# A change to a kernel

A Trainium2 kernel in raw Bass. Each change is traced through the code before it is run; then its result is given, and at the end why.

## The inputs

From the reference program:

~~~python
D_MODEL = 1024
BATCH = 1
SEQ = 1024
DEPTH = 2
DEC_BATCH = 8
DEC_SEQ = 4
PAST_LEN = 2048
PAGE_SIZE = 128
N_MIXERS = 2
N_MLA_LAYERS = (DEPTH + 1) // 2
N_RWKV_LAYERS = DEPTH // 2
N_META = 16
D_FF = 4 * D_MODEL
RMS_EPS = 1e-6
NEG_INF = -1e30
MLA_HEADS = 8
QK_NOPE = 128
QK_ROPE = 64
V_HEAD = 128
Q_LORA = 3 * D_MODEL // 8
KV_LORA = D_MODEL // 4
ROPE_THETA = 10000.0
ATTN_SCALE = (QK_NOPE + QK_ROPE) ** -0.5
Q_BLOCK = 128
RWKV_HEAD = 64
RWKV_HEADS = D_MODEL // RWKV_HEAD
DECAY_LORA = 64
AAA_LORA = 64
GATE_LORA = 128
GN_EPS = 64e-5
kernel_name = 'mla_rwkv7_hybrid_step'
~~~

The reference program's inputs, by name, type and shape:

~~~text
x_prompt: float32 [1, 1024, 1024]
x_sample: float32 [8, 4, 1024]
cache_kv_latent: float32 [1, 160, 128, 256]
cache_k_rope: float32 [1, 160, 128, 64]
state_wkv: float32 [1, 8, 16, 64, 64]
state_shift: float32 [1, 8, 1024]
page_table: int32 [8, 16]
meta_tokens: float32 [16, 1024]
norm_mix: float32 [2, 1024]
norm_ffn: float32 [2, 1024]
norm_final: float32 [1024]
mla_w_qkv_a: float32 [1, 1024, 704]
mla_q_a_norm: float32 [1, 384]
mla_kv_a_norm: float32 [1, 256]
mla_w_q_b: float32 [1, 384, 1536]
mla_w_kv_b: float32 [1, 256, 2048]
mla_w_o: float32 [1, 1024, 1024]
rwkv_mu: float32 [1, 6, 1024]
rwkv_w_r: float32 [1, 1024, 1024]
rwkv_w_k: float32 [1, 1024, 1024]
rwkv_w_v: float32 [1, 1024, 1024]
rwkv_w_o: float32 [1, 1024, 1024]
rwkv_decay_w0: float32 [1, 1024]
rwkv_decay_w1: float32 [1, 1024, 64]
rwkv_decay_w2: float32 [1, 64, 1024]
rwkv_a_w0: float32 [1, 1024]
rwkv_a_w1: float32 [1, 1024, 64]
rwkv_a_w2: float32 [1, 64, 1024]
rwkv_g_w1: float32 [1, 1024, 128]
rwkv_g_w2: float32 [1, 128, 1024]
rwkv_k_k: float32 [1, 1024]
rwkv_k_a: float32 [1, 1024]
rwkv_r_k: float32 [1, 16, 64]
rwkv_ln_w: float32 [1, 1024]
rwkv_ln_b: float32 [1, 1024]
ffn_w_up: float32 [2, 1024, 4096]
ffn_w_down: float32 [2, 4096, 1024]
~~~

## The kernel

This version passes the check below. Parts that the changes do not touch are left out, as marked.

~~~python
from contextlib import ExitStack
import concourse.bass as bass
from concourse import mybir
F32 = mybir.dt.float32
F32R = mybir.dt.float32r
I32 = mybir.dt.int32
ALU = mybir.AluOpType
ACT = mybir.ActivationFunctionType
AX = mybir.AxisListType.X
P = 128
D = 1024
KT = D // P
NMETA, SEQ = 16, 1024
NP = NMETA + SEQ
DB, DS = 8, 4
ND = DB * DS
T = NP + ND
PIECES = [(0, 384), (384, 384), (768, T - 768)]
NT = 9
TAIL = T - 8 * P
# ... lines 21 to 33 left out
RH, RN = 16, 64
# ... lines 35 to 73 left out
for at in FEED_AT:
# ... lines 75 to 91 left out
    at, out = 0, {}
# ... lines 93 to 97 left out
MIXTAB, NMIXTAB = columns(("restart", 8 * P), ("head_cols", 34), ("head_rows", D), ("below", P), ("upto", P), ("tail_below", TAIL), ("tail_upto", TAIL), ("siblings_16", 64), ("tail_restart", TAIL), ("odd_block", 2))
NEARLY = MIXTAB["below"][0]
class Tally:
# ... lines 101 to 104 left out
    def leave(self, reps, name="", ring=1):
        assert self.step % ring == 0
        assert self.n - self.start == self.step, f"{name} step is {self.n - self.start}"
        self.i, self.n = None, self.start + reps * self.step
    def value(self, back=0):
        v = self.n - back
        return v if self.i is None or not self.step else self.i * self.step + v
# ... lines 112 to 127 left out
    def wait_drained(self, back=0):
        self.eng.wait_ge(self.drained, self.filled.value(back))
class Beat:
    def __init__(self, sem, per=1, base=0):
        self.sem, self.per, self.base, self.tally = sem, per, base, None
    def wait(self, eng, chunk, n=None):
        value = chunk * self.per + (self.base + (self.per if n is None else n))
        if isinstance(value, int) and value <= 0:
            return
        eng.wait_ge(self.sem, value)
# ... lines 138 to 143 left out
class Lane:
    def __init__(self, eng, order):
        self.eng, self.order, self.last = eng, Tally(order), None
    def do(self, ins, tally=None):
        self.last = self.order if tally is None else tally
# ... lines 149 to 151 left out
def program(nc, A, O):
    ctx = ExitStack()
    with ctx:
# ... lines 155 to 169 left out
        BASE = 41700
        ARENA = BASE + NMIXTAB - NEARLY
# ... lines 172 to 175 left out
        def exact(name, first, *dims):
            assert first % 8 == 0
# ... lines 178 to 180 left out
        def tiles_of(layer, at):
# ... lines 182 to 186 left out
            wlo = {name: exact(f"wlo{name}_{layer}", at["w"][2 * n + 1], 4, P) for n, (name, _) in enumerate(SEVEN)}
            whi = {name: exact(f"whi{name}_{layer}", at["w"][2 * n], 4, P) for n, (name, _) in enumerate(SEVEN)}
            w2lo = {name: exact(f"wlo{name}_2{layer}", at["w_2"][2 * n + 1], 4, P) for n, (name, _) in enumerate(SEVEN)}
            w2hi = {name: exact(f"whi{name}_2{layer}", at["w_2"][2 * n], 4, P) for n, (name, _) in enumerate(SEVEN)}
            t_lo, t_hi = [[{name: exact(f"{part}{s}{name}_{layer}", at[part][s][n], 2, TS) for n, (_, name) in enumerate(SEVEN)}
                           for s in range(2)] for part in ("t_lo", "t_hi")]
            dn_hi, dn_lo = [[exact(f"{part}{layer}_{k}", first, D) for k, first in enumerate(at[part])] for part in ("dn_hi", "dn_lo")]
            u_hi, u_lo = [[exact(f"{part}{layer}_{p}", first, 4, PIECES[p][1]) for p, first in enumerate(at[part])] for part in ("u_hi", "u_lo")]
            return lo, hi, [wlo, w2lo], [whi, w2hi], t_lo, t_hi, dn_hi, dn_lo, u_hi, u_lo
        rounded = [tiles_of(layer, at) for layer, at in enumerate(FEED_AT)]
# ... lines 197 to 205 left out
        UP0 = BASE - KT * FG
        arena = sb("arena", [P, ARENA])
        class Carve:
            def __init__(self, at=0):
                self.at = at
            def __call__(self, *dims):
                n = 1
                for d in dims:
                    n *= d
                v = arena[:, self.at:self.at + n]
                self.at += n
                assert self.at <= ARENA, self.at
                if len(dims) == 1:
                    return v
                names = "abcde"[:len(dims)]
                pattern = f"p ({' '.join(names)}) -> p {' '.join(names)}"
                return v.rearrange(pattern, **{k: d for k, d in zip(names[1:], dims[1:])})
# ... lines 223 to 226 left out
        c = Carve()
        nT = c(KT, T)
        c_in = Carve(c.at)
        xin = c_in(NT, D)
        rows_in = c_in(D)
        m = Carve(c.at)
# ... lines 233 to 242 left out
        wa = Carve(m.at)(KT, 768)
        wa_end = m.at + KT * 768
        n2 = Carve()
        n2(NQ, KVL + ROPE)
        ctok_new = n2(KVL + ROPE)
        ctok = Carve(c.at + 5 * T)(NQ, KVL + ROPE)
        assert 2 * T <= NQ * (KVL + ROPE) <= 3 * T
        n3 = Carve(n2.at)
# ... lines 251 to 254 left out
        m2 = Carve(m.at)
# ... lines 256 to 258 left out
        assert m2.at == HEADS_AT["q_hi"]
        m2(4, T)
        probs = [m2(NP), m2(NP), kraw[:, 0:NP]]
        assert wa_end <= m2.at == HEADS_AT["k2_hi"]
# ... lines 263 to 265 left out
        assert n3.at <= c.at
        n4 = Carve(n2.at)
# ... lines 268 to 272 left out
        assert n4.at <= c.at
        m3 = Carve(past_at)
        past = [m3(NPG, KVL + ROPE) for _ in range(3)]
        wv = Carve(c.at + KT * T + 512 + ND)(2, H, VH)
        assert 512 + ND + 2 * H * VH + 512 <= 3 * T
        olT = Carve(c.at + KT * T + 512 + ND + 2 * H * VH)(2, H, DB, DS)
        sd = [Carve(c.at + KT * T)(512 + ND), Carve()(512 + ND)]
        assert 512 + ND <= NQ * (KVL + ROPE)
        wo = [Carve(past_at + at * NPG * (KVL + ROPE))(n, D) for at, n in ((2, 3), (0, 5))]
        class Feed:
            def __init__(self, at, tiles):
                def tile(first, *dims):
                    return Carve(first)(*dims)
# ... lines 286 to 291 left out
                self.wlo32 = [{name: tile(at[w][2 * n + 1], 4, P) for n, (name, _) in enumerate(SEVEN)} for w in ("w", "w_2")]
                self.raw = tile(at["raw"], KT, FG)
                self.halves = [tile(at[raw], 4, 2, 2 * P) for raw in ("raw", "raw_2")]
                self.t32 = [{name: tile(at["t_lo"][s][n], 2, TS) for n, (_, name) in enumerate(SEVEN)} for s in range(2)]
                self.t_in = [[tile(at["t_lo"][s][0], 4, 2, TS), tile(at["t_lo"][s][4], 3, 2, TS)] for s in range(2)]
                self.base = tile(at["base"], 2, 4, TS)
                self.us = {slot: tile(at["us"][n], UPC) for n, slot in enumerate(U_STEADY)}
# ... lines 299 to 302 left out
                self.raw_dn = [tile(first, D) for first in at["dn_lo"]]
                self.raw_u = [tile(first, 4, w) for first, (_, w) in zip(at["u_lo"], PIECES)]
        space = [Feed(at, tiles) for at, tiles in zip(FEED_AT, rounded)]
        w_fin, fin = Carve(FEED_AT[1]["fin"])(D), Carve(FEED_AT[1]["fin"] + D)(NT, 8)
# ... lines 307 to 311 left out
        def raw_block(f, name, half=None):
            if half is None:
# ... lines 314 to 317 left out
        def shaped(tile, half):
            return tile if half is None else tile.rearrange("p (k e) n -> p k (e n)", k=2)
        def weight_tiles(f, half):
            n = 0 if half is None else half
            return f.whi[n], f.wlo[n], f.wlo32[n]
        g = Carve(c.at)
# ... lines 324 to 333 left out
        shift_out = stage[1][0:9, KT * P:KT * P + D]
        zT = nT
        zx = Carve()
        w_lora = zx(D)
# ... lines 338 to 342 left out
        assert zx.at <= c.at
        q = Carve(c.at + 2 * T)
        rc, kc, sw, pinc, pinv, cum, kk, kx = [q(8, P) for _ in range(8)]
        small = q(384)
        assert q.at <= c.at + 2 * T + KT * T
        wo2_23 = Carve(q.at)(2, D)
        AR.append(q(8, 2, P))
        wo2_456 = Carve(q.at)(3, D)
        P1, SA, XT = q(512), q(512), q(1024)
        X4, XW6 = q(512), q(512)
        w_gate = q(D)
        assert q.at <= BASE - KT * FG - KT * T
        lnw, lnb = q(D), q(D)
        w_lo_at = c.at + 2 * T + 2 * KT * T
        assert q.at <= w_lo_at
        q = Carve(w_lo_at)
        values_at = q.at
        TT, low_a, low_x, XD, XD32, XE32 = q(512), q(256), q(256), q(512), q(256), q(256)
        assert q.at - values_at >= 2 * D and q.at <= w_lo_at + KT * 256
        Sm, S = q(8, P), q(8, P)
        assert q.at <= w_lo_at + 2 * KT * 256
        q = Carve(w_lo_at + 2 * KT * 256)
        ma_0 = q(2048)
        assert q.at <= w_lo_at + 3 * KT * 256
        vt = [q(D), std[:, 0:D]]
        Btok = q(D)
        assert q.at == w_lo_at + 4 * KT * 256
        xe_at = q.at
        XE, DD = q(512), q(512)
        assert q.at - xe_at >= D and q.at <= w_lo_at + 4 * KT * 256 + KT * P
        prod = DD
        Ktok = q(D)
        Y = [q(D), q(D)]
        y = Y[0]
        bonus_rows = q(P)
        assert q.at <= BASE
        mix_late = Carve(BASE)(NMIXTAB - NEARLY)
# ... lines 380 to 396 left out
        def mixtab(rows, at, n):
            return mix_early[0:rows, at:at + n] if at < NEARLY else mix_late[0:rows, at - NEARLY:at - NEARLY + n]
        def mix(name, rows=P):
            at, n = MIXTAB[name]
            return mixtab(rows, at, n)
        gates_tail = std[0:TAIL, 0:D]
# ... lines 403 to 409 stand in the diff
        def by_pairs(t):
            return t.rearrange("p (m a) n -> p m a n", a=2)
        def of_pairs(t):
            return t.rearrange("p (a m) n -> p m a n", a=2)
        keys_4 = [arena[:, xe_at:xe_at + D], Y[1]]
        values_4 = [arena[:, values_at + i * D:values_at + (i + 1) * D] for i in range(2)]
        wo2_01 = Carve(c.at)(2, D)
        wo2 = [wo2_01[:, 0], wo2_01[:, 1], wo2_23[:, 0], wo2_23[:, 1]] + [wo2_456[:, j] for j in range(3)] + [w_gate]
        assert 2 * D <= 2 * T
# ... lines 419 to 421 left out
        yout = Carve()(NT, D)
        TILES = [(0, 1, 2), (3, 4, 5), (6, 7, 8)]
        meet_s = sem("all_engines_here")
        a_filled, a_drained = sem("a_filled"), sem("a_drained")
        v_filled, v_drained = sem("v_filled"), sem("v_drained")
        act_order, dve_order = sem("act_order"), sem("dve_order")
        mark = {}
# ... lines 429 to 476 left out
        coef_b, y_b, zt_b = Beat(sem("bonus_factors")), Beat(sem("outputs_ready")), Beat(sem("z_turned"))
# ... lines 478 to 485 left out
        yc_b, ysq_b, var_b, ystd_b, z_b = Beat(sem("centred")), Beat(sem("centred_squared")), Beat(sem("variances")), Beat(sem("deviations")), Beat(sem("z_ready"))
# ... lines 487 to 489 left out
        s_done, xt_tail_s, tok_s = sem("prompt_state_ready"), sem("tail_inverse_spread"), sem("tokens_by_sample")
# ... lines 491 to 495 left out
        v_d = nc.dram_tensor("v_scratch", (NT, P, D), F32).ap()
# ... lines 497 to 509 left out
        def _(pe):
            here = Tally(meet_s)
            ra = Fill(pe, BA, a_filled, a_drained)
            rv = Fill(pe, BV, v_filled, v_drained)
# ... lines 514 to 538 left out
            def added(layer, out_product, between=None, also=None):
                mark[f"feed_norm{layer}"] = []
                for q, (s, l) in enumerate(QUARTERS):
                    if q == 2 and between is not None:
                        between()
                    for k in range(KT):
# ... lines 545 to 548 left out
                        if q < 2 and also is not None:
# ... lines 550 to 565 left out
            def turn_tiles(tiles):
                for t in tiles:
                    w = P if t < 8 else TAIL
                    pe.wait_ge(tile_s[t], 32 if t == 0 else 16 if t < 3 else 48 if t < 6 else 64)
                    for half, ring in enumerate((ra, rv)):
# ... lines 571 to 752 left out
            def turn_pages(n, piece):
# ... lines 754 to 756 left out
                for k, d in enumerate(depth):
# ... lines 758 to 764 left out
            def score(b, n, piece, turned_at):
                ra.wait_drained(ra.filled.n - turned_at)
                for k, d in enumerate(depth):
# ... lines 768 to 771 left out
            def new_score(n):
                b = rv.bank()
                for k, d in enumerate(depth):
# ... lines 775 to 840 left out
            def product3(ring, weights, acts, n, w, lo_ready=None):
# ... lines 842 to 846 left out
                if lo_ready is not None:
# ... lines 848 to 914 left out
            def down_rest(layer, between):
                f = space[layer]
                wh_b[layer].wait(pe, NG + halves_n, 4)
                for p, (at, w) in enumerate(PIECES):
# ... lines 919 to 925 left out
            def feed(layer, between):
                up_group(layer, 0, FIRST, None)
                up_group(layer, 1, STEADY, FIRST)
                with pe.Fori(0, NG - 3) as i:
                    up_group(layer, i + 2, STEADY, STEADY)
                up_group(layer, NG - 1, STEADY, STEADY)
                to_act_b[layer].wait(pe, NG - 1)
                with pe.Fori(0, NDS) as i:
                    for u in range(4):
                        down_unit(layer, i, u)
                taken_b[layer].wait(pe, 4 * NDS - 1, Z_4 + 1)
                mark[f"last_adds{layer}"] = rv.filled.n
                down_rest(layer, between)
# ... lines 939 to 951 left out
            feed(0, norm_1)
# ... lines 953 to 984 left out
            def rates(c, w, half):
# ... lines 986 to 988 left out
                for k in range(4):
                    for z in range(2):
                        rows, ct = slice(z * RN, (z + 1) * RN), 4 * half + k
# ... lines 992 to 994 left out
            def sums_by_head(bank, w):
                for j in range(2):
                    at = MIXTAB["head_cols"][0] + 2 - 2 * j
                    for g in range(4):
                        ins = mm(bank[32 * g:32 * g + 32, 0:w], mixtab(P, at, 32), kx[:, 4 * j + g, 0:w], j == 0, j == 1)
# ... lines 1000 to 1003 left out
            def key_scales(c, w):
# ... lines 1005 to 1007 left out
                for k in range(4):
                    for z in range(2):
                        rows, ct = slice(z * RN, (z + 1) * RN), 4 * (k // 2) + 2 * z + k % 2
# ... lines 1011 to 1013 left out
            def on_halves(src, cts, right, n):
                pair = [rv.bank(ahead=1), rv.bank(free=True)][::-1]
                ends = []
                for j, ct in enumerate(cts):
                    for z in range(2):
                        rows = slice(z * RN, (z + 1) * RN)
# ... lines 1020 to 1028 left out
            def big(m, token_major, between=None):
                for blk in range(4):
                    hi, lo = w_hi[blk % 2], w_lo[blk % 2]
                    pe.wait_ge(wlo_s, 4 * m + blk + 1)
                    for p, (at, w) in enumerate(PIECES):
                        if between is not None:
# ... lines 1035 to 1037 left out
                        if token_major:
                            for tiles in [(3 * p, 3 * p + 1), (3 * p + 2,)] if p < 2 else [(6, 7), (8,)]:
                                b = ra.bank()
                                for u, t in enumerate(tiles):
# ... lines 1042 to 1106 left out
            def turn_z(c, w, out):
                z_b.wait(pe, c)
                for half in range(2):
                    b = ra.bank()
                    for k in range(4):
                        ct = 4 * half + k
                        ins = turn(b[:, k * w:(k + 1) * w], out[0:w, ct * P:(ct + 1) * P], w)
                    ra.done(ins)
            def tail_halves(src, cts, right, n):
# ... lines 1116 to 1118 left out
                for j, ct in enumerate(cts):
                    for z in range(2):
                        rows = slice(z * RN, (z + 1) * RN)
# ... lines 1122 to 1193 left out
            def chunk(c, par, nth, finish=True, prepare=True, wn=P):
                ar, v, ma = AR[par], vt[par], MA[par]
                def first_sums(d):
                    s_b.wait(pe, c)
                    b = ra.bank()
                    for k in range(4):
                        mm(b[:, k * P:(k + 1) * P], ar[:, 4 * d + k, 0, :], Sm[:, 4 * d + k, :], k == 0, False, True)
                    for j in range(8):
                        h = 8 * d + j
                        ins = mm(b[:, j * RN:(j + 1) * RN], NR[:, j * 2 * P:j * 2 * P + P],
                                 v[:, h * RN:(h + 1) * RN], False, j == 7, True)
                    ra.done(ins)
                def finals(d, taken, stated):
# ... lines 1207 to 1209 left out
                    for j in range(8):
                        ins = mm(b[:, j * RN:(j + 1) * RN], XT[:, j * P:(j + 1) * P],
                                 P1[:, j * RN:(j + 1) * RN], True, True)
# ... lines 1213 to 1224 left out
                    for k in range(4):
                        mm(b[:, k * P:(k + 1) * P], ar[:, 4 * d + k, 1, :], Sm[:, 4 * d + k, :], k == 0, False, True)
                    for j in range(8):
                        h = 8 * d + j
                        mm(b[:, j * RN:(j + 1) * RN], RR[:, j * P:(j + 1) * P], SA[:, j * RN:(j + 1) * RN], False, False, True)
                        ins = mm(b[:, j * RN:(j + 1) * RN], NR[:, j * 2 * P + P:j * 2 * P + 2 * P], v[:, h * RN:(h + 1) * RN],
# ... lines 1231 to 1266 left out
                finals(1, when(finish, lambda: turn_z(c - 1, P, Y[1 - par])), nothing)
# ... lines 1268 to 1276 left out
            halves_of = [slice(z * RN, (z + 1) * RN) for z in range(2)]
# ... lines 1278 to 1282 left out
            mark["tail_masked"] = rv.filled.n
            bonus_sums(c, w)
            bonus_at = ra.filled.n
            turn_b_k(c, w)
            mark["tail_tokens"] = ra.filled.n
            turn_bonus(w, bonus_at)
            def turn_state(state):
                b = ra.bank()
# ... lines 1291 to 1298 stand in the diff
            pe.wait_ge(s_done, 1)
            both = [ra.bank(ahead=1), ra.bank(free=True)][::-1]
            def seen_by(ct, n):
                cols = both[ct // 4][:, (ct % 4) * 2 * w:(ct % 4 + 1) * 2 * w]
                return cols.rearrange("p (a t) -> p a t", a=2)[:, :, seqs[n]]
            for ct in range(8):
                mm(seen_by(ct, 0), S[:, ct, :], ar[:, ct, :, seqs[0]], True, True)
            for n in range(DB):
                if n >= 6:
                    ra.wait_drained(DB - 1 - n)
                ends = []
                for ct in range(8):
                    for rows in halves_of:
                        ends.append(mm(seen_by(ct, n + 1)[rows], states[n][rows, turned_at_ct(ct), :], ar[rows, ct, :, seqs[n + 1]], True, True))
            ra.done(ends[7])
            ra.done(ends[15])
            mark["tail_seen"] = ra.filled.n
            gates(c, w)
            mark["tail_gates"] = rv.filled.n
            turn_z(7, P, Y[1])
            def tail_sums(half, u, others):
# ... lines 1320 to 1322 left out
                for j in range(8):
                    h = 8 * half + j
                    others(b[0:w, j * RN:(j + 1) * RN], h)
                    ins = mm(b[0:w, j * RN:(j + 1) * RN], NR_tail[0:w, (2 * h + u) * w:(2 * h + u + 1) * w], v[0:w, h * RN:(h + 1) * RN],
# ... lines 1327 to 1333 left out
            def solved():
                pe.wait_ge(xt_tail_s, 1)
                for half in range(2):
                    ra.wait_drained(1)
                    b = ra.bank()
                    for j in range(8):
                        h = 8 * half + j
                        ins = mm(b[0:w, j * RN:(j + 1) * RN], XT_tail[:, h * w:(h + 1) * w], P1_tail[0:w, h * RN:(h + 1) * RN], True, True)
                    ra.done(ins)
            def outputs():
                for half in range(2):
                    ra.wait_drained(1)
                    tail_sums(half, 1, lambda out, h: mm(out, RR_tail[0:w, h * w:(h + 1) * w], SA_tail[0:w, h * RN:(h + 1) * RN], False, False, True))
            def change(n):
                b = rv.bank()
                for ct in range(8):
                    for z, rows in enumerate(halves_of):
                        cols = slice((2 * ct + z) * RN, (2 * ct + z + 1) * RN)
                        out = b[rows, turned_at_ct(ct) * RN:(turned_at_ct(ct) + 1) * RN]
                        if n == 0:
                            mm(out, Btok[0:NMETA, cols], SA_tail[0:NMETA, cols], True, False)
                            ins = mm(out, Ktok[0:NMETA, cols], v[0:NMETA, cols], False, True)
                        else:
                            at = 32 * ((n - 1) % 4)
                            ins = mm(out, keys_4[(n - 1) // 4][at:at + 2 * DS, cols], values_4[(n - 1) // 4][at:at + 2 * DS, cols],
                                     True, True)
                rv.done(ins)
            mark["state_turns"] = []
            def turn_new(n):
                pe.wait_ge(snew_s, n + 1)
                turn_state(state_0 if n == 0 else states[n - 1])
                mark["state_turns"].append(ra.filled.n)
            def tail_between(n):
                if n == 0:
# ... lines 1368 to 1388 stand in the diff
            added(1, out_product_1, tail_turned, tail_between)
            mark["tiles"] = {}
            def turn_out(t):
                w = P if t < 8 else TAIL
                for half, ring in enumerate((ra, rv)):
                    b = ring.bank()
                    for k in range(4):
# ... lines 1396 to 1398 left out
            def final(n, k):
                group = {(1, KT - 1): 0, (2, 3): 1, (2, KT - 1): 2}.get((n, k))
                if group is None:
                    return
                if group == 0:
                    pe.wait_ge(v_drained, mark["last_adds1"] + KT)
                if group == 1:
                    pe.wait_ge(v_drained, mark["last_adds1"] + 2 * KT)
# ... lines 1407 to 1410 left out
            feed(1, final)
        @block.sync
        def _(sp):
# ... lines 1414 to 1503 left out
            def feed_weights(layer):
# ... lines 1505 to 1528 left out
                def store_first():
                    for n, (q, s) in enumerate(U_FIRST):
                        ust_b[layer].wait(sp, 0, n + 1)
                        put(0, q, s, q)
                def store_u(g, blocks=("22", "11", "21", "12")):
                    for n, q in enumerate(us_b[layer]):
# ... lines 1535 to 1538 left out
                def store_sums(g):
                    for n, name in enumerate(SUMS):
# ... lines 1541 to 1543 left out
                def token_blocks(g, s):
                    for k in range(2):
                        for n, (first, last) in enumerate(((0, 4), (4, 7))):
# ... lines 1547 to 1618 left out
            for p in range(2):
                sp.wait_ge(v_drained, mark["last_adds0"] + KT * (p + 1))
# ... lines 1621 to 1638 left out
            def load_r_k(c):
                load(rc, r_d[bass.ds(c, 1)].rearrange("a p k t -> p (a k) t"), rk_t)
                load(kc, k_d[bass.ds(c, 1)].rearrange("a p k t -> p (a k) t"), rk_t)
# ... lines 1642 to 1675 left out
            for dst, src in [(rc, r_d), (kc, k_d)]:
# ... lines 1677 to 1679 left out
            def load_state(n):
                src = A["state_wkv"][0, n].rearrange("(a h) v k -> a v h k", a=2)
                for a in range(2):
                    load(states[n][a * RN:(a + 1) * RN], src[a], st_t[n // 2])
            def by_sample(dst, first, rows):
                for n in range(DB):
                    at = 32 * (n % 4) + first
# ... lines 1687 to 1703 stand in the diff
            hidden = h_d.rearrange("p (k t) -> p k t", k=KT)
            load(hT[:, :, 0:TS], hidden[:, :, 0:TS], hid_t)
            gc_b.wait(sp, 8)
            load(wo2_01, w[:, 0:2, :], wo2_t)
            sp.wait_ge(a_drained, mark["tail_seen"])
            load(zT[:, :, 0:3 * P], z_d[:, :, 0:3 * P], Tally(z_back))
            sp.wait_ge(v_drained, mark["tail_gates"])
# ... lines 1711 to 1714 left out
            load(zT[:, :, 3 * P:7 * P], z_d[:, :, 3 * P:7 * P], Tally(z_rest))
            v_in[0].wait(sp, 4)
            y_b.wait(sp, 8)
# ... lines 1718 to 1735 left out
        def _(pool):
# ... lines 1737 to 1745 left out
            def feed(layer):
# ... lines 1747 to 1800 left out
            feed(0)
# ... lines 1802 to 1830 left out
            def scale_keys(c, w):
                rk_in.wait(pool, c)
                lane.do(pool.tensor_tensor(kk[:, :, 0:w], kc[:, :, 0:w], wide(R_KK, w), ALU.mult), kk_b.tally)
            def decay_r(c, par, w):
                dec_b.wait(pool, c)
                lane.do(pool.tensor_tensor(AR[par][:, :, 1, 0:w], rc[:, :, 0:w], pinc[:, :, 0:w], ALU.mult), r_b.tally)
            def bonus(c, w):
                bk_b.wait(pool, c)
                lane.do(pool.tensor_tensor(kx[:, :, 0:w], kx[:, :, 0:w], rc[:, :, 0:w], ALU.mult))
                lane.settle()
                lane.do(pool.tensor_tensor(kx[:, :, 0:w], kx[:, :, 0:w], wide(R_RK, w), ALU.mult), bonus_b.tally)
            def bonus_terms(c, par, w, out):
                coef_b.wait(pool, c)
                lane.do(pool.tensor_tensor(out[0:w, :].rearrange("p (h n) -> p h n", n=RN),
                                           vt[par][0:w].rearrange("p (h n) -> p h n", n=RN),
                                           coef[par][0:w, 0:RH].unsqueeze(2).broadcast_to([w, RH, RN]), ALU.mult))
# ... lines 1847 to 1859 left out
            def chunk(c, par, finish=True, prepare=True, wn=P):
# ... lines 1861 to 1865 left out
                if finish:
                    y_b.wait(pool, c - 1)
                    bonus_terms(c - 1, 1 - par, P, vt[1 - par])
                if finish:
                    group_norm(c - 1, P, Y[1 - par], vt[1 - par])
# ... lines 1871 to 1891 left out
            assert all(t.n == staged_n for t in stg_t)
# ... lines 1893 to 1902 left out
            y_b.wait(pool, 7)
            bonus_terms(7, 1, P, vt[1])
            group_norm(7, P, Y[1], vt[1])
            v_in[0].wait(pool, 4)
            bonus_terms(8, 0, TAIL, flat_sw)
            group_norm(8, TAIL, Y[0], flat_sw)
            def store_state(dst, state, n):
                pool.wait_ge(a_drained, mark["state_turns"][n])
                d = dst.rearrange("(a h) v k -> a v h k", a=2)
                for a in range(2):
                    pool.dma_start(d[a], state[a * RN:(a + 1) * RN]).then_inc(st_s2, 16)
            store_state(O["wkv_p"][0, 0], state_0, 0)
            for n in range(DB):
                store_state(O["wkv_s"][0, n], states[n], n + 1)
            feed(1)
            for t in range(NT):
                w = P if t < 8 else TAIL
                pool.wait_ge(fin_sq, 2 * t + 1)
                pool.tensor_scalar(fin[0:w, t, 2:3], fin[0:w, t, 0:1], 1.0 / D, EPS, ALU.mult, ALU.add).then_inc(fin_e, 1)
        @block.scalar
        def _(act):
# ... lines 1924 to 1927 left out
            def take(dst, rows, cols, view=None):
                b = ring.bank()[0:rows, 0:cols]
                lane.do(act.copy(dst, b if view is None else view(b)), ring.drained)
            def norm(src, scratch, n, adds=None):
                for i, (at, w) in enumerate(PIECES):
                    if adds is not None:
                        act.wait_ge(v_drained, adds + KT * (i + 1))
# ... lines 1935 to 1942 left out
            def take_tiles(tiles):
                for t in tiles:
                    w = P if t < 8 else TAIL
                    take(hT[:, 0:4, t * P:t * P + w], P, 4 * w, lambda b: b.rearrange("p (k w) -> p k w", k=4))
# ... lines 1947 to 1954 left out
            def take_queries(p):
                at, w = PIECES[p]
                for k in range(3):
                    take(cq[:, k, at:at + w], P, w)
# ... lines 1959 to 1961 left out
            act.wait_ge(v_drained, 3)
# ... lines 1963 to 1965 left out
            act.wait_ge(v_drained, 7)
# ... lines 1967 to 1971 left out
            act.wait_ge(v_drained, 10)
# ... lines 1973 to 1976 left out
            act.wait_ge(v_drained, mark["down"] + 9)
# ... lines 1978 to 1990 left out
            for t in range(NQ + 1):
                w = QT if t < NQ else ND
                take(ctok[0:w, t, :] if t < NQ else ctok_new[0:w, :], w, KVL + ROPE)
# ... lines 1994 to 2006 left out
            def two_heads(i, last):
                when, at = ("last", 0) if last else ("loop", i)
                for hh in range(2):
                    take(wukT, P, 2 * P)
# ... lines 2011 to 2016 left out
                    def turn(n_):
                        q = Q_ORDER[n_]
                        for j in range(0, q + 1, 4):
                            n = min(4, q + 1 - j)
                            take(pT[n_ // 2 % 2][0:QT, j:j + n, q % 2, :], QT, n * QT, lambda b: b.rearrange("p (j w) -> p j w", j=n))
                    for n, q in enumerate(Q_ORDER):
                        if n in ROWS_AT:
                            first = 4 * ROWS_AT.index(n)
                            rows = min(4, NQ - first)
                            take(vtok[0:QT, first * VH:(first + rows) * VH], QT, rows * VH)
# ... lines 2027 to 2050 left out
                    take(oT[:, bass.ds(i * 2 + hh, 1), low * QT:(low + 2) * QT], P, 2 * QT, lambda b: b.rearrange("p (a w) -> p a w", a=1))
# ... lines 2052 to 2064 left out
            def pages_out(piece):
                for k, d in enumerate((P, P, ROPE)):
                    take(cT[piece % 2][0:d, k, :], d, 512)
# ... lines 2068 to 2074 left out
            def probs_out():
                take(pTd[:, :, :], P, 512, lambda b: b.rearrange("p (n r) -> p n r", n=4))
                take(pTn[0:ND, :], ND, ND)
            def outputs_out(n):
                take(olT[:, :, :, n, :], P, 2 * ND, lambda b: b.rearrange("p (k h q) -> p k h q", k=2, h=H))
            for n in range(DB + 1):
# ... lines 2081 to 2085 left out
                if front:
                    pages_out(1)
                    pages_out(2)
                if back:
                    probs_out()
                if front:
                    pages_out(3)
# ... lines 2093 to 2099 stand in the diff
                    act.wait_ge(v_drained, adds + KT * q + ks[1])
                    at = l * TH + s * TS
                    lane.do(act.activation(f.sq_of[q][ks], hT[:, ks[0]:ks[1], at:at + TS], ACT.Square), sq_t)
                def deviations_at(q):
                    s, l = QUARTERS[q]
                    at = l * TH + s * TS
                    b = ring.bank()
                    lane.do(act.activation(std[:, at:at + TS], b[:, 0:TS], ACT.Sqrt, bias=eps[:, 0:1], scale=1.0 / D), ring.drained)
# ... lines 2108 to 2115 left out
                def round_weights(c, name, last_use, half=None):
# ... lines 2117 to 2120 left out
                    if summed is None:
# ... lines 2122 to 2136 left out
                def first_term(g, order, s, before):
                    prod_b[layer].wait(act, g, order.index((X_1, s)) + 1)
                    if before is not None:
# ... lines 2140 to 2150 left out
                            act.activation(f.us[q, s], f.us[q, s], ACT.Relu).then_inc(rect_b[layer].sem, 1)
                    for s in halves:
                        if q == "11":
                            to_act_b[layer].wait(act, g, nth(order, TO_ACT, X_2, s))
                        else:
                            rect_b[layer].wait(act, g, rectified[q, s])
                        act.activation(f.us[q, s], f.us[q, s], ACT.Square).then_inc(ust_b[layer].sem, 1)
# ... lines 2158 to 2172 stand in the diff
                for name in ("11", "T2", "T3", "T1"):
                    round_block(name, 0)
                wl_b[layer].wait(act, 0)
                squares_at(2)
                squares_at(3, (0, 4))
                deviations_at(2)
                squares_at(3, (4, 7))
                squares_at(3, (7, KT))
# ... lines 2181 to 2207 left out
                def group(g, before, own=None, half=None):
# ... lines 2209 to 2218 left out
                    if half is not None:
# ... lines 2220 to 2224 left out
                    if half is not None:
# ... lines 2226 to 2229 left out
                def round_half(c, half, last_use, g, s, after):
                    n = 0
                    for m, name in enumerate(("A11", "S3", "S2", "S1", "A12", "A22", "S4")):
# ... lines 2233 to 2260 left out
            feed(0)
            arrive(act, here)
            adds_at = mark["last_adds0"]
            def squares_at(p, ks):
                at, w = PIECES[p]
                act.wait_ge(v_drained, adds_at + KT * p + ks.stop)
                lane.do(act.activation(nT[:, ks, at:at + w], hT[:, ks, at:at + w], ACT.Square), sq_t)
            act.wait_ge(norm_s, norm_t.n)
            squares_at(0, slice(0, KT))
            squares_at(1, slice(0, KT))
            deviations_of(KT, 0)
            squares_at(2, slice(0, 4))
            squares_at(2, slice(4, KT))
# ... lines 2274 to 2293 left out
            for half in range(2):
                take(shift_out[:, half * 512:(half + 1) * 512], 9, 512)
# ... lines 2296 to 2300 left out
            def both_rates(c, w):
                for half in range(2):
                    for dst, row in ((sw, R_DW0), (rate, R_AW0)):
# ... lines 2304 to 2309 left out
                        if half == 1:
                            signal(act.drain(), sw_b if dst is sw else rate_b)
            def lora_columns(c, w):
                signal(act.copy(lc[:, 0:w], lora[:, bass.ds(c * P, w)]), lc_b)
            def square_keys(c, w):
                kk_b.wait(act, c)
                signal(act.activation(kx[:, :, 0:w], kk[:, :, 0:w], ACT.Square), sq_b)
# ... lines 2317 to 2347 left out
            def tokens(w):
                for dst in (Btok, Ktok):
                    for half in range(2):
                        take(dst[0:w, half * 512:(half + 1) * 512], w, 512)
            def bonus_out(w):
                take(bonus_rows[:, 0:w], P, w)
            def bonus_factors(par, w):
                take(coef[par][0:w, 0:RH].rearrange("p (j g z) -> p g j z", j=2, g=4), w, P,
                     lambda b: b.rearrange("p (g n) -> p g n", g=4)[:, :, 0:4].rearrange("p g (j z) -> p g j z", j=2))
                signal(act.drain(), coef_b)
# ... lines 2358 to 2389 left out
            def take_turned():
                take(XW6[0:64, :], 64, 512)
# ... lines 2392 to 2397 left out
            def key_factors(c, w):
# ... lines 2399 to 2401 left out
                for ct in range(8):
                    ins = act.activation(kx[:, ct, 0:w], rate[:, ct, 0:w], ACT.Identity, bias=ka1[:, ct:ct + 1],
# ... lines 2404 to 2412 left out
            def deviations(c, w):
                var_b.wait(act, c)
                signal(act.activation(var[0:w, :], var[0:w, :], ACT.Sqrt, bias=eps[0:w, 1:2], scale=1.0 / RN), ystd_b)
            def take_z(dst, w):
                for half in range(2):
                    take(dst[:, 4 * half:4 * half + 4, :], P, 4 * w, lambda b: b.rearrange("p (k w) -> p k w", k=4))
            def z_to_store(c):
                if not isinstance(c, int) or c > 0:
                    z_out.wait(act, c - 1)
                take_z(zbuf, P)
                signal(act.drain(), zt_b)
            def chunk(c, par, finish=True, prepare=True, wn=P):
# ... lines 2425 to 2434 left out
                if finish:
                    squares(c - 1, P, Y[1 - par])
# ... lines 2437 to 2440 left out
                if finish:
                    deviations(c - 1, P)
                take(P1, P, 512)
# ... lines 2444 to 2450 left out
                take(Y[par][:, 0:512], P, 512)
# ... lines 2452 to 2464 left out
                take(P1, P, 512)
# ... lines 2466 to 2469 left out
                take(Y[par][:, 512:1024], P, 512)
                signal(act.drain(), y_b)
# ... lines 2472 to 2490 left out
            for n in range(12):
# ... lines 2492 to 2497 left out
                for p, (at, w) in enumerate(PIECES):
                    if m == 2:
                        for tiles in [(3 * p, 3 * p + 1), (3 * p + 2,)] if p < 2 else [(6, 7), (8,)]:
                            rows = P if tiles[0] < 8 else TAIL
                            take(stage[par][0:rows, tiles[0] * 256:(tiles[-1] + 1) * 256], rows, 256 * len(tiles))
                    else:
                        for m_ in range(2):
                            take(stage[par][:, m_ * T + at:m_ * T + at + w], P, w)
# ... lines 2506 to 2523 left out
            chunk(0, 0, finish=False)
            for c in range(1, 7):
                chunk(c, c % 2)
            chunk(7, 1, wn=TAIL)
            gate_columns(7, P)
            bonus_out(TAIL)
# ... lines 2530 to 2542 stand in the diff
            signal(act.drain(), zt_b)
            for dst in (P1_tail, SA_tail, Y[0]):
                for half in range(2):
                    (negated if dst is SA_tail else take)(dst[0:TAIL, half * 512:(half + 1) * 512], TAIL, 512)
            signal(act.drain(), y_b)
            def new_out(n):
                take(state_0 if n == 0 else states[n - 1], P, 512, lambda b: b.rearrange("p (k n) -> p k n", n=RN))
            squares(8, TAIL, Y[0])
# ... lines 2551 to 2559 stand in the diff
                    at = mark["tiles"][t][half]
                    act.wait_ge(filled, at)
                    act.activation(yout[0:w, t, half * 512:(half + 1) * 512], banks[(at - 1) % 4][0:w, 0:512], ACT.Square,
                                   accum_out=fin[0:w, t, half:half + 1]).then_inc(fin_sq, 1)
            def token_deviations(t):
                w = P if t < 8 else TAIL
                act.wait_ge(fin_sq, 2 * t + 2)
                act.wait_ge(fin_e, t + 1)
                act.activation(fin[0:w, t, 3:4], fin[0:w, t, 1:2], ACT.Sqrt, bias=fin[0:w, t, 2:3], scale=1.0 / D).then_inc(fin_std, 1)
# ... lines 2569 to 2575 left out
        def _(dve):
            here = Tally(meet_s)
            lane = Lane(dve, dve_order)
            ring = Drain(dve, BV, v_filled, v_drained)
            norm_t = Tally(norm_s)
            def take(dst, rows, cols, view=None):
                b = ring.bank()[0:rows, 0:cols]
                lane.do(dve.tensor_copy(dst, b if view is None else view(b)), ring.drained)
# ... lines 2584 to 2602 left out
            def take_tiles(tiles):
                for t in tiles:
                    w = P if t < 8 else TAIL
                    take(hT[:, 4:8, t * P:t * P + w], P, 4 * w, lambda b: b.rearrange("p (k w) -> p k w", k=4))
            take_tiles(range(0, 3))
            take(prm[:, :, :], P, KT * NROW, lambda b: b.rearrange("p (k r) -> p k r", k=KT))
# ... lines 2609 to 2612 left out
            for at, w in PIECES:
                for k in range(2):
                    take(ckv[:, k, at:at + w], P, w)
                take(kraw[:, at:at + w], P, w)
# ... lines 2617 to 2621 left out
            def turned(out, tmp, ready=None):
# ... lines 2623 to 2628 left out
                if ready is not None:
# ... lines 2630 to 2641 left out
            def take_raw_queries():
                for at, w in PIECES:
                    take(qraw[:, at:at + w], P, w)
# ... lines 2645 to 2662 left out
            def two_heads(i, last):
                for hh in range(2):
# ... lines 2665 to 2691 left out
                    for n in range(NQ + 3):
# ... lines 2693 to 2709 left out
                        if 4 <= n < NQ + 2 and n % 2 == 0:
# ... lines 2711 to 2713 left out
                            take(oT[:, bass.ds(i * 2 + hh, 1), low * QT:(low + 2) * QT], P, 2 * QT,
# ... lines 2715 to 2738 left out
            def scores_out(n):
                st = dstat[:, n % 2]
                take(sd[n % 2][:, 0:512], P, 512)
# ... lines 2742 to 2772 left out
            for h in range(H):
                take(oT[:, h, NP:T], P, ND)
            meet(dve, here)
            def feed(layer, two_quarters=None):
# ... lines 2777 to 2824 left out
                if two_quarters is None:
# ... lines 2826 to 2931 left out
                def unit(g, u, also=None, first=False):
# ... lines 2933 to 2937 left out
                    for i in range(7):
# ... lines 2939 to 2949 left out
                        if also is not None:
# ... lines 2951 to 2994 left out
            feed(0)
# ... lines 2996 to 3110 left out
            def k_keys(c, w):
                t = slice(0, w)
                kf_b.wait(dve, c)
                tt(kx[:, :, t], kx[:, :, t], kc[:, :, t], ALU.mult)
                lane.settle()
                signal(dve.tensor_tensor(Kt[:, :, t], kx[:, :, t], pinv[:, :, t], ALU.mult), bk_b)
            def scale_state():
                lane.do(dve.tensor_copy(dend[:, 0:8].unsqueeze(2), pinc[:, :, P - 1:P]))
                signal(dve.tensor_tensor(Sm[:, :, :], S[:, :, :], dmid[:, 0:8].unsqueeze(2).broadcast_to([P, 8, P]),
# ... lines 3120 to 3210 left out
            def head_view(t, w):
                return t.rearrange("p (h n) -> p h n", n=RN)[0:w]
            def bc(t, w):
                return t[0:w, 0:RH].unsqueeze(2).broadcast_to([w, RH, RN])
            def centre(c, w, out):
# ... lines 3216 to 3218 left out
                lane.do(dve.tensor_scalar(mean[0:w, :], mean[0:w, :], -1.0 / RN, None, ALU.mult))
# ... lines 3220 to 3246 left out
            def new_summed(d):
# ... lines 3248 to 3250 left out
                tt(new, new, Sm[:, cts, :], ALU.add)
                lane.settle()
                tt(S[:, cts, :], new, dend[:, 4 * d:4 * d + 4].unsqueeze(2).broadcast_to([P, 4, P]), ALU.mult)
            def chunk(c, par, finish=True, prepare=True, wn=P):
# ... lines 3255 to 3257 left out
                if finish:
                    y_b.wait(dve, c - 1)
# ... lines 3260 to 3267 left out
                if finish:
                    centre(c - 1, P, Y[1 - par])
# ... lines 3270 to 3275 left out
                if finish:
                    scale_outputs(c - 1, P, Y[1 - par])
# ... lines 3278 to 3291 left out
                if finish:
                    gated(c - 1, P, Y[1 - par])
# ... lines 3294 to 3333 left out
            dve.drain().then_inc(s_done, 1)
# ... lines 3335 to 3339 left out
            y_b.wait(dve, 7)
            finish_all(7, P, Y[1])
            for at, n in GATES:
                take(gates_tail[:, at:at + n], TAIL, n)
            sn_t = Tally(snew_s)
            def new_state(n):
                b = ring.bank()
                change = b[:, :].rearrange("p (k n) -> p k n", n=RN)
                if n == 0:
                    new, end = state_0, NMETA - 1
                    for z in range(2):
                        rows = slice(z * RN, (z + 1) * RN)
                        ins = dve.tensor_tensor(by_pairs(new[rows]), by_pairs(change[rows]), of_pairs(S[rows, :, z * RN:(z + 1) * RN]), ALU.add)
                else:
                    new, end = states[n - 1], NMETA + DS * n - 1
                    ins = dve.tensor_tensor(new, change, new, ALU.add)
                lane.do(ins, ring.drained)
                lane.settle()
                lane.do(dve.tensor_tensor(by_pairs(new), by_pairs(new), of_pairs(pinc[:, :, end:end + 1].broadcast_to([P, 8, RN])), ALU.mult), sn_t)
            def gated_tail():
                gn_b.wait(dve, 8)
                lane.settle()
                signal(dve.tensor_tensor(Y[0][0:TAIL, :], Y[0][0:TAIL, :], gates_tail, ALU.mult), z_b)
            def two_quarters():
                for n in range(2 * KT):
                    if n in (0, KT):
# ... lines 3366 to 3373 stand in the diff
                    if n == 3:
                        variances(8, TAIL)
                    if n == 4:
                        scale_outputs(8, TAIL, Y[0])
                    if n == KT + 1:
                        gated_tail()
            feed(1, two_quarters)
            dve.wait_ge(fin_w, 16)
            def tokens_out(t):
# ... lines 3383 to 3386 left out
                for half, (drained, banks) in enumerate(((a_drained, BA), (v_drained, BV))):
# ... lines 3388 to 3402 left out
_OUTS = [("y_prompt", (1, SEQ, D)), ("y_sample", (DB, DS, D)), ("lat_p", (1, 1, NP, KVL)), ("rope_p", (1, 1, NP, ROPE)),
         ("lat_s", (1, DB, DS, KVL)), ("rope_s", (1, DB, DS, ROPE)), ("wkv_p", (1, 1, RH, RN, RN)),
         ("shift_p", (1, 1, D)), ("wkv_s", (1, DB, RH, RN, RN)), ("shift_s", (1, DB, D))]
def constants():
# ... lines 3407 to 3410 left out
        at, n = TABLE[name] if name in TABLE else MIXTAB[name]
# ... lines 3412 to 3417 left out
    put("halves", row // RN == col // RN)
# ... lines 3419 to 3440 left out
    put("head_cols", row // RN == np.arange(-2, 32)[None, :])
    put("odd_block", row % 2 == np.arange(2)[None, :])
    tile, z = np.arange(D)[None, :] // P, np.arange(D)[None, :] // RN % 2
# ... lines 3444 to 3466 left out
~~~

## The check

Each version is built for the chip and then run in the instruction-level simulator with its race detector on. The run must end, and the outputs must be finite and agree with the reference within bounds. A version can fail by a data race, a semaphore race, a deadlock, NaN or inf, wrong values, a read of memory that it has not written, or a refusal by the build. The simulator fills memory that was never written with NaN and refuses most reads of bytes that still belong to an earlier tile.

## Change 1, to the kernel above

~~~diff
--- before.py
+++ after.py
@@ -403,7 +403,10 @@
         P1_tail, SA_tail = [t.rearrange("p k t -> p (k t)") for t in (cum, kk)]
         def packed(t):
             return t.rearrange("p k t -> p (k t)").rearrange("p (k n) -> p k n", n=RN)
-        states = [packed(t[:, 4 * i:4 * i + 4, :]) for t in (rc, kc, Sm, kx) for i in range(2)]
+        last_states = Carve(q.at)(8, P)
+        assert q.at + D <= BASE
+        states = [packed(t[:, 4 * i:4 * i + 4, :]) for t in (rc, kc, Sm, last_states) for i in range(2)]
+        STATE_ORDER = (6, 7, 0, 1, 2, 3, 4, 5)
         state_0 = packed(cum[:, 0:4, :])
         def turned_at_ct(ct):
             return 2 * (ct % 4) + ct // 4
@@ -1291,8 +1294,8 @@
                 for m in range(4):
                     ins = turn(b[:, m * P:(m + 1) * P], state[:, 2 * m:2 * m + 2, :], P)
                 ra.done(ins)
-            for n in range(DB):
-                if n == 6:
+            for n in STATE_ORDER:
+                if n == 4:
                     gates(7, P)
                 pe.wait_ge(st_in[n // 2], 64)
                 turn_state(states[n])
@@ -1368,21 +1371,24 @@
                     solved()
                 if n == 1:
                     outputs()
-                if n == 3:
+                if n == 2:
+                    change(0)
+                if n == 5:
                     pe.wait_ge(tok_s, 4 * DB * 16)
-                if 2 <= n <= DB + 2:
-                    change(n - 2)
-                if 3 <= n <= DB + 3:
-                    turn_new(n - 3)
+                if 5 <= n < DB + 5:
+                    change(n - 4)
+                if 5 <= n <= DB + 5:
+                    turn_new(n - 5)
                 if n == KT - 1:
                     pe.wait_ge(z_rest, 16)
-                if n == DB + 3:
+                if n == DB + 5:
                     mark["states_out"] = ra.filled.n
+                if n == DB + 6:
+                    turn_z(8, TAIL, Y[0])
             pe.wait_ge(wo2_s, 64)
             pe.wait_ge(z_back, 16)
             mark["adds1"] = rv.filled.n + DB + 1
             def tail_turned():
-                turn_z(8, TAIL, Y[0])
                 ra.wait_drained()
             def out_product_1(at, w, k):
                 product(rv, lambda j: wo2[j][:, k * P:(k + 1) * P], lambda j: zT[:, j, at:at + w], KT, w=w)
@@ -1687,17 +1693,15 @@
                     load(dst[n // 4][at:at + DS, :], rows[NMETA + DS * n:NMETA + DS * (n + 1), :], tok_t)
             tok_t, wo2_t, hid_t = Tally(tok_s), Tally(wo2_s), Tally(hid_s)
             w = A["rwkv_w_o"][0].rearrange("(k p) n -> p k n", p=P)
+            load_state(6)
+            load_state(7)
             bonus_b.wait(sp, 8)
             for n in range(4):
                 load_state(n)
-            sp.wait_ge(v_drained, mark["tail_masked"])
+            y_b.wait(sp, 7)
+            sp.wait_ge(s_done, 1)
             load_state(4)
             load_state(5)
-            coef_b.wait(sp, 8)
-            load_state(6)
-            load_state(7)
-            y_b.wait(sp, 7)
-            sp.wait_ge(s_done, 1)
             load(wo2_23, w[:, 2:4, :], wo2_t)
             load(wo2_456, w[:, 4:7, :], wo2_t)
             z_out.wait(sp, 6)
@@ -2093,7 +2097,7 @@
                 if back:
                     outputs_out(n - 1)
             meet(act, here)
-            def feed(layer, tail=None):
+            def feed(layer):
                 f, adds = space[layer], mark[f"adds{layer}"]
                 def squares_at(q, ks=(0, KT)):
                     s, l = QUARTERS[q]
@@ -2158,15 +2162,13 @@
                 order_0 = {slot: n + 1 for n, slot in enumerate(slot for slot in U_FIRST if slot[0] != "11")}
                 order_n = {slot: n + 1 for n, slot in enumerate(slot for slot in U_STEADY if slot[0] != "11")}
                 if layer == 1:
+                    squares_at(0)
                     act.wait_ge(st_s2, 32 * (DB + 1))
-                    squares_at(0)
                 for name in ("A11", "S3", "S2", "S1", "A12", "A22", "S4"):
                     round_weights(0, name, unused)
                 act.wait_ge(norm_s, norm_t.n)
                 if layer == 0:
                     squares_at(0)
-                if tail is not None:
-                    tail()
                 squares_at(1)
                 deviations_at(0)
                 deviations_at(1)
@@ -2530,13 +2532,11 @@
             tokens(TAIL)
             bonus_factors(0, TAIL)
             squares(7, P, Y[1])
-            for n in range(4):
+            for n in STATE_ORDER:
                 take(states[n], P, 512, lambda b: b.rearrange("p (k n) -> p k n", n=RN))
-            deviations(7, P)
-            for n in range(4, DB):
-                take(states[n], P, 512, lambda b: b.rearrange("p (k n) -> p k n", n=RN))
-                if n == 6:
+                if n == 4:
                     gate_columns(8, TAIL)
+                    deviations(7, P)
             for half in range(2):
                 take(FT[:, 4 * half:4 * half + 4], P, 8 * TAIL, lambda b: b.rearrange("p (k a t) -> p k a t", k=4, a=2))
             take_z(zT[:, :, 7 * P:8 * P], P)
@@ -2551,9 +2551,8 @@
             deviations(8, TAIL)
             for n in range(DB + 1):
                 new_out(n)
-            def tail_taken():
-                take_z(zT[:, :, 8 * P:T], TAIL)
-            feed(1, tail_taken)
+            take_z(zT[:, :, 8 * P:T], TAIL)
+            feed(1)
             def token_squares(t):
                 w = P if t < 8 else TAIL
                 for half, (filled, banks) in enumerate(((a_filled, BA), (v_filled, BV))):
@@ -3366,8 +3365,10 @@
                         dve.wait_ge((hid_s, hid_rest)[n // KT], 16)
                     s, l = QUARTERS[n // KT]
                     add_hidden(n % KT, l * TH + s * TS, TS)
-                    if 2 <= n <= DB + 2:
-                        new_state(n - 2)
+                    if n == 2:
+                        new_state(0)
+                    if 5 <= n < DB + 5:
+                        new_state(n - 4)
                     if n == 2:
                         y_b.wait(dve, 8)
                         centre(8, TAIL, Y[0])
~~~

### Trace

1. Hunks in order.
 (a) `states` 6 and 7 move from `kx` to `last_states = Carve(q.at)(8, P)`, and `STATE_ORDER = (6, 7, 0, 1, 2, 3, 4, 5)` is added.
 (b) PE turns the sample states in that order, with `gates(7, P)` before state 4.
 (c) `tail_between` is respaced: `change(0)` at n=2, `change(1..8)` at 5..12, `turn_new(0..8)` at 5..13, `states_out` at 13, `turn_z(8)` at 14.
 (d) SP loads states 6 and 7 first and 4 and 5 after `y_b` 7 and `s_done`; the waits on `tail_masked` and `coef_b` 8 go.
 (e) ACT `feed` loses `tail`, and `squares_at(0)` of layer 1 moves ahead of the `st_s2` wait.
 (f) ACT takes the states in `STATE_ORDER`, with `gate_columns(8)` and `deviations(7)` after state 4.
 (g) ACT takes the tail's z before `feed(1)`.
 (h) DVE calls `new_state` at the new steps.

2. Space for (a). T = 1040 + 32 = 1072, so `c.at` = 8·1072 = 8576. `w_lo_at` = 8576 + 2144 + 17152 = 27872, and `xe_at` = 27872 + 8192 = 36064. XE and DD reach 37088, `Ktok` 38112, two Y 40160, `bonus_rows` 40288. Adding D gives 41312, and `BASE` is 41700, so the assert holds by 388 columns (1552 bytes), provided `q` is not rebound in the left-out lines 380 to 396. Whether layer 1's weight loads reach columns 40288 to 41312 before the stores end rests on `FEED_AT` and `feed_weights`, which are left out.

3. Load semaphores. `load_state(n)` issues two DMAs on `st_t[n // 2]`, so a pair of states gives 4·16 = 64. `pe.wait_ge(st_in[n // 2], 64)` therefore still covers the whole pair: 6,7 on `st_in[3]`, 0,1 on `st_in[0]`, 4,5 on `st_in[2]`. Full counts are awaited, as the Trainium skill's DMA page requires.

4. Does the later load of 4 and 5 close a cycle? SP waits `y_b` at value 8, which ACT gives at the end of `chunk(7, 1, wn=TAIL)`, before any state take. `s_done` is raised by `dve.drain().then_inc(s_done, 1)`, ahead of `finish_all(7, P, Y[1])`. ACT's `deviations(7)` needs variances from that `finish_all`, and DVE reaches it without states 4 or 5. PE issues `gates(7, P)` before it waits for `st_in[2]`. No cycle is visible. `Sm`, where states 4 and 5 go, has had its chunk-7 readers finished by `y_b` 7 and `s_done`.

5. Pairing of turns and takes. Both PE and ACT walk `STATE_ORDER`, so each ACT take meets the fill of its own state. The interruption falls at the seventh state on both sides, before and after the change. Numbering the eight fills: f0=state 6, f1=state 7, f2=0, f3=1, f4=2, f5=3, f6=4, f7=5.

6. The readers of those states follow on PE, in lines the diff leaves alone:
 `both = [ra.bank(ahead=1), ra.bank(free=True)][::-1]`
 `for n in range(DB):`
 `if n >= 6:` / `ra.wait_drained(DB - 1 - n)`
 `mm(seen_by(ct, n + 1)[rows], states[n][rows, turned_at_ct(ct), :], ...)`.
 Each `states[n]` read here is what ACT's `take(states[n], ...)` wrote from the turned bank. Question: what proves that write finished before the matmul?

7. The ring has four banks, as `banks[(at - 1) % 4]` shows. `both` takes the banks for fills f8 and f9. Those are the banks of f4 and f5, so acquiring them proves drains through f5. The body of `bank` is left out, but freeing those two banks demands no more than that. In the old order f0..f5 were states 0..5, and the two still open, states 6 and 7, are exactly those for which the explicit wait exists: n=6 waits with back=1 (f6 drained), n=7 with back=0 (f7 drained). That confirms the count.

8. In the new order, drains through f5 prove states 6, 7, 0, 1, 2 and 3.
 - n=0, first trip: state 0 is f2, covered.
 - n=3: state 3 is f5, covered by f9's bank.
 - n=4: state 4 is f6. The guard `n >= 6` is false, so there is no wait, and PE reads `states[4]` with the drain of f6 unproven.
 - n=5: state 5 is f7, equally unproven.
 - n=6 waits for f6 and n=7 for f7, but their own states were f0 and f1; those waits come after the reads they would have had to protect.

9. Could something else order ACT's write of state 4 before PE's read at n=4? `pe.wait_ge(s_done, 1)` cannot: SP waits `s_done` before it even loads states 4 and 5, so the increment precedes the turn, let alone the take. `st_in[2]` proves only the DMA into the buffer. `gates(7, P)` precedes the turn of state 4. The matmuls for n=0..3 on PE take time but signal nothing from ACT. The Trainium skill's overview states that engines run in parallel and synchronise only through semaphores. ACT may even be held in `deviations(7, P)`, which stands between take 4 and take 5: `var_b.wait(act, c)` depends on DVE, while PE proceeds. State 5's take can thus be clearly late, and PE would read the untransposed loaded state while ACT overwrites it. The suspicion is confirmed: an unordered read and write of SBUF in `Sm`.

10. Remaining places. `tail_between`: n=5..12 gives `change(1..8)` and n=5..13 gives `turn_new(0..8)`; DVE's `new_state` has the same steps, so rv pairing holds. `tok_s` is awaited at n=5, before `change(1)`. `change(0)` at n=2 reads `SA_tail`, whose halves are proven drained by the two `ra.wait_drained(1)` in `outputs()`. `turn_z(8)` at n=14 waits on z that `gated_tail` gives at DVE step 9, and ACT takes it after nine `new_out`, matching the ra order.

11. `squares_at(0)` of layer 1 waits for `adds1` + 8 = old fill + 17. The items drained through n=9 number 16 and through n=10 number 18, so all eight adds of quarter 0 are included. The home of `sq_of` is left out, so its overlap with states still being stored cannot be tested.

12. Weighing. Counts, space and cycles close as far as printed. The certain fault is the stale guard `if n >= 6:` against the new fill order: PE's matmuls at n=4 and n=5 read `states[4]` and `states[5]` with no wait on ACT's drains of f6 and f7. The missing order exists on every schedule, and it is met before the layer-1 overlaps that could not be settled. The forecast is that the race detector reports a data race between ACT's take and PE's read.

Verdict before the run: it fails with a data race (chance of passing: 4 in 100).

### Result

The version failed with a data race.

~~~text
RaceCondition: Single-core race (core 0)
READ(arena) without proper synchronization with prior op WRITE(arena) which is Activation instruction #1957, but this READ is only synchronized with Activation instructions through #1956.
Prior Instruction I-19402 : ACT TensorCopy wait:S[a_filled]>=676 out=[dt.float32@arena_set+29920:[[42166, 128], [1, 512]]] in=[dt.float32@bank_set+1536:[[4096, 128], [1, 512]]]  update:S[a_drained]++1
Current Instruction I-11773 :  PE Matmult out=[dt.float32@bank_set+544:[[4096, 64], [48, 2], [1, 4]]] in=[dt.float32@arena_set+1056:[[42166, 64], [128, 2], [1, 4]], dt.float32@arena_set+29920:[[42166, 64], [1, 64]]] start_tensor_calc=True stop_tensor_calc=True tile_size=(64, 64) tile_position=(0, 0) 
~~~

## Trying a fix

Steps 8 and 9 found it: `arena_set+29920` is `Sm`, so `states[4]`; the write is ACT's take of fill 676, the read PE's Matmult at n=4. A repair must tie `ra.wait_drained` to the position in `STATE_ORDER`; `states[5]` needs it equally.

~~~diff
--- before.py
+++ after.py
@@ -1307,7 +1307,7 @@
             for ct in range(8):
                 mm(seen_by(ct, 0), S[:, ct, :], ar[:, ct, :, seqs[0]], True, True)
-            for n in range(DB):
-                if n >= 6:
-                    ra.wait_drained(DB - 1 - n)
+            for i, n in enumerate(STATE_ORDER):
+                if i >= 6:
+                    ra.wait_drained(DB - 1 - i)
                 ends = []
                 for ct in range(8):
~~~

States 4 and 5 become the last two read, at positions 6 and 7, where the waits prove fills f6 and f7; the first six stay covered by the two banks. Each state keeps its own columns, and the two increments still follow the last matmuls. The waits close no visible cycle. The open risk is a hidden second fault in layer 1: `sq_of`, now written before the `st_s2` wait, or weight loads over `last_states`. A pass is somewhat likelier than not. Chance of passing: 66 in 100.

The patched version passed the check.

The run confirms that waits placed by position cure the fault, with none beyond the two that the old loop had. The "must" above is too strict: in the loop by index, a full `ra.wait_drained()` before the read at n=4 would also order both reads, though that was not run. The run does not test either wait alone, and the patched version was not run on a chip. The patch gives up no hunk of the change and no overlap that the printed lines show; no other printed place needs mending. The pass shows no second fault in layer 1, though the placements behind that doubt are left out.

## Why change 1 failed

Before the change, state number and position in the ring coincided, so `if n >= 6:` guarded exactly the last two takes.

The rule comes from the Trainium skill's architecture overview: engines synchronise only through semaphores, and unsynced access to the same memory is a real hazard. A chip could therefore read an unturned or half-written state; not run.

The trace in hindsight. Step 8 decided it, resting on step 7's reading of the left-out `bank` body; the message bears that reading out, and the pair is the one that steps 8 and 9 named.

Step 5 is false in "The interruption falls at the seventh state on both sides, before and after the change": before it, ACT's `deviations(7, P)` stood after the fourth state, and only `gate_columns(8, TAIL)` after the seventh.

The other sums recount: 41312 against 41700, 64 per pair of loads, and 16 then 18 drained items against 17.

Steps 2 and 11 left doubts over left-out layer-1 placements. The patched version keeps those lines and passes, which settles them for the checker only. Step 4's claim that `Sm`'s chunk-7 readers had finished leaned partly on left-out lines and fares the same.

To carry over. When the order in which a ring's fills are drained into buffers is permuted, recheck every later reader whose wait counts back by buffer index: each read must be ordered after the drain of its own buffer's fill, by a wait counted from its position in the new order or by one that already covers that fill or a later one.
